# A change to a kernel

A Trainium2 kernel in raw Bass. Each change is traced through the code before it is run; then its result is given, and at the end why.

## The inputs

From the reference program:

~~~python
D_MODEL = 1024
BATCH = 1
SEQ = 1024
DEPTH = 1
HEAD_DIM = 64
ATT_GROUPS = ((128, 1), (512, 4), (2048, 16))
HEADS_PER_GROUP = 4
N_ATT_HEADS = HEADS_PER_GROUP * len(ATT_GROUPS)
ATT_WIDTH = N_ATT_HEADS * HEAD_DIM
ATT_MERGED = HEADS_PER_GROUP * HEAD_DIM
BLK = 128
POOL_WINDOWS = (2, 4, 8, 16)
POOL_GROUP_WIDTH = 3 * D_MODEL // 16
POOL_WIDTH = POOL_GROUP_WIDTH * len(POOL_WINDOWS)
D_FF = 4 * D_MODEL
N_IN = 3 * ATT_WIDTH + POOL_WIDTH + 2 * D_MODEL
NORM_EPS = 1e-6
ALIBI_MAX_BIAS = 8.0
GRID_W = 64
N_ATT_HEADS_2 = 8
ATT_HEAD_DIM = 64
D_ATT = N_ATT_HEADS_2 * ATT_HEAD_DIM
WIN_H_MAX = 8
WIN_W = 16
Q_BLOCK_W = 16
KV_BLOCK_W = Q_BLOCK_W + WIN_W
N_COL_BLOCKS = GRID_W // Q_BLOCK_W
D_REC = D_MODEL
N_REC_BLOCKS = 16
REC_BLOCK = D_REC // N_REC_BLOCKS
CONV_W = 4
LRU_C = 8.0
N_DIR = 2
D_FF_2 = 4 * D_MODEL
EPS = 1e-6
D_IN = 3 * D_ATT + 2 * D_REC + 2 * D_MODEL
SPLITS = [int(v) for v in np.cumsum([D_ATT, D_ATT, D_ATT, D_REC, D_REC, D_MODEL])]
def setup_inputs(seed=0):
    out = dict(first_inputs(seed))
    for name, value in second_inputs(seed + 1).items():
        if name != "x":
            out[name + "_2"] = value
    return out
def setup_inputs(seed=0):
    import zlib
    import numpy as np
    out = dict(_drawn_inputs(seed))
    spreads = {}
    factors = {'norm_mix_g': 4.162, 'norm_mlp_g': 3.072, 'rpb_2': 64.0, 'b_rg_a_2': 8.0, 'b_rg_i_2': 8.0}
    for name, (base, spread) in spreads.items():
        noise = np.random.default_rng([zlib.crc32(name.encode()), seed]).standard_normal(out[name].shape)
        drawn = base * np.exp(spread * noise) if base else spread * noise
        out[name] = __import__('jax').numpy.asarray(drawn.astype(out[name].dtype))
    for name, factor in factors.items():
        out[name] = (out[name] * factor).astype(out[name].dtype)
    return out
~~~

## The kernel

This version passes the check below. Parts that the changes do not touch are left out, as marked.

~~~python
from contextlib import ExitStack
import numpy as np
import concourse.bass as bass
from concourse import mybir
F32 = mybir.dt.float32
FR = mybir.dt.float32r
ALU = mybir.AluOpType
ACT = mybir.ActivationFunctionType
AXX = mybir.AxisListType.X
P = 128
S = 1024
D = 1024
KT = D // P
HC = 512
EPS = 1e-6
KB = 1024
# ... lines 17 to 19 left out
PW = 96
# ... lines 21 to 34 left out
AHEAD = 4
# ... lines 36 to 38 left out
SPLIT_NORM = {0: 0, 2: 1}
SPREADS = (1, 2, 4, 5, 6)
# ... lines 41 to 52 left out
def build(nc, xT, wstream, vecs, consts, mask2, bias2, outT, x2):
    ctx = ExitStack()
    with ctx:
# ... lines 56 to 65 left out
        a_hi = at("a_hi", [P, KT, S], A0, FR)
        a_lo = at("a_lo", [P, KT, S], A0 + 32 * KB, FR)
        b_hi = at("b_hi", [P, KT, S], B0, FR)
        b_lo = at("b_lo", [P, KT, S], B0 + 32 * KB, FR)
        res = at("res", [P, KT, S], G0)
        zt = at("zt", [P, 2, S], Z0)
# ... lines 72 to 74 left out
        sq = at("sq", [P, 2, S], T0)
        sqsum = at("sqsum", [P, S], T0 + 8 * KB)
        diag = at("diag", [P, KT, P], T0 + 12 * KB)
        sqsum_g = at("sqsum_g", [P, S], Z0)
# ... lines 79 to 132 left out
        ones = const("ones", [P, 128])
# ... lines 134 to 145 left out
        msg = const("msg", [P, 8])
# ... lines 147 to 151 left out
        assert off[0] <= nc.sbuf_usable_end, (off[0], nc.sbuf_usable_end)
        ps = [ctx.enter_context(nc.psum_tensor(f"ps{i}", [P, 2, HC], F32)) for i in range(2)]
        pa = ctx.enter_context(nc.psum_tensor("pa", [P, 4, HC], F32))
        def pair(t):
# ... lines 156 to 161 stand in the diff
        sems = {}
        def sem(name):
            if name not in sems:
                sems[name] = ctx.enter_context(nc.semaphore(name))
            return sems[name]
# ... lines 167 to 172 left out
        def load_unit(sp, u, slot, first=False):
            if not first:
                sp.wait_ge(s_wlo, u - 1)
            sp.dma_start(w_raw[:, slot:slot + 1], wstream[:, bass.ds(u, 1)]).then_inc(s_w[slot], 16)
        def split_hi(act, u, slot, half_u, t_free):
            act.wait_ge(s_w[slot], 16 * (half_u + 1))
            if t_free is not None:
                act.wait_ge(s_mm, t_free)
            nc.scalar.activation(w_hi[:, slot], w_raw[:, slot], ACT.Copy).then_inc(s_whi, 1)
        def split_lo(dve, u, slot, t_free):
            dve.wait_ge(s_whi, u + 1)
            if t_free is not None:
                dve.wait_ge(s_mm, t_free)
            nc.vector.tensor_tensor(w_lo[:, slot], w_raw[:, slot], w_hi[:, slot].bitcast(F32),
                                    ALU.subtract).then_inc(s_wlo, 1)
        def product(slot, out, xh, xl, k, first, last, kk=None, m=P, wofs=None, kp=P):
            kk = k if kk is None else kk
            wofs = kk * P if wofs is None else wofs
            mm = None
            for n, (w, x) in enumerate(((w_hi, xh), (w_hi, xl), (w_lo, xh))):
                for c in range(2):
                    mm = nc.tensor.matmul(out[0:m, c], w[0:kp, slot, wofs:wofs + m],
                                          x[0:kp, k, c * HC:(c + 1) * HC],
                                          start=first and n == 0, stop=last and n == 2)
            return mm
        def unit8(pe, u, slot, t, xh, xl, m=P, kp=P, nk=KT):
            pe.wait_ge(s_wlo, u + 1)
            mm = None
            for k in range(nk):
                mm = product(slot, pair(t), xh, xl, k, k == 0, k == nk - 1, m=m, kp=kp)
            mm.then_inc(s_mm, 1)
        @block.sync
        def _(sp):
            sp.dma_start(vec[:], vecs).then_inc(sem("s_const"), 16)
            sp.dma_start(cst[:], consts).then_inc(sem("s_const"), 16)
            for k in range(KT):
                sp.dma_start(res[:, k], xT[k * P:(k + 1) * P]).then_inc(sem(f"s_x{k}"), 16)
            load_unit(sp, 0, 0, True)
            load_unit(sp, 1, 1, True)
            def units(u0, u1):
                with sp.Fori(u0 // 2, u1 // 2) as i:
                    for slot in range(2):
                        load_unit(sp, 2 * i + slot, slot)
            def out_stage(b, src):
                st = STAGES[f"out{b}"]
                for n in range(KT):
                    if n >= 2:
                        sp.wait_ge(s_outD, st.d + n - 1)
                    else:
                        sp.wait_ge(sem(f"s_msplit{b}"), KT)
                    sp.dma_start(zt[:, n % 2], src[n * P:(n + 1) * P]).then_inc(sem(f"s_xr{b}{n % 2}"), 16)
                    load_unit(sp, st.u + n + 2, n % 2)
            units(2, STAGES["out1"].u + 2)
            out_stage(1, xT)
            units(STAGES["mlp1"].u + 2, STAGES["att2"].u + 2)
# ... lines 228 to 234 stand in the diff
            units(STAGES["mlp2"].u + 2, N_UNITS)
            for k in range(KT):
                sp.wait_ge(sem("s_nrm2"), k + 1)
                sp.dma_start(outT[k * P:(k + 1) * P], res[:, k]).then_inc(sem("s_done"), 16)
            sp.wait_ge(sem("s_done"), 16 * KT)
# ... lines 240 to 253 left out
        VB = {1: 2, 2: 4}
# ... lines 255 to 257 left out
        def unit_at(b, t):
            for m in range(AHEAD, 3 * NP_[b] + EXTRA):
                if (48 * (m + 1 - AHEAD) - 1) // FILL == t:
# ... lines 261 to 263 left out
        def _(pool):
            nc.gpsimd.memset(ones[:], 1.0).then_inc(sem("s_pc"), 1)
            nc.gpsimd.memset(mhalf[:], -0.5).then_inc(sem("s_pc"), 1)
            nc.gpsimd.memset(tick[:], 0.0).then_inc(sem("s_gsum"), 1)
            def norm_power(i):
# ... lines 269 to 282 stand in the diff
            for z in range(8):
                if z < 4:
                    pool.wait_ge(s_outA, STAGES["att1"].a + 3 * N_PAIR1 + z + 1)
                else:
                    pool.wait_ge(s_outA, STAGES["pool"].a + z - 3)
                if z:
                    pool.wait_ge(sem("s_pooled"), z)
                for lv in range(z // 2 + 1):
                    dst, src, shift = win[0:PW, lv % 2], win[0:PW, 1 - lv % 2], 1 << lv
                    if lv == 0:
                        nc.gpsimd.tensor_tensor(dst[:, PADL + 1:], res[0:PW, z, 1:], res[0:PW, z, 0:S - 1], ALU.add
                                                ).then_inc(sem("s_win"), 1)
                        ins = nc.gpsimd.tensor_tensor(dst[:, PADL:PADL + 1], res[0:PW, z, 0:1],
                                                      dst[:, PADL - 1:PADL], ALU.add)
                        nwin += 1
                    else:
                        ins = nc.gpsimd.tensor_tensor(dst[:, PADL:], src[:, PADL:], src[:, PADL - shift:SP_ - shift],
# ... lines 300 to 308 left out
            with pool.Fori(0, KT) as n:
                pool.wait_ge(s_outD, st.d + 2 * n + 2)
                nc.gpsimd.tensor_tensor(res[:, bass.ds(n, 1)], zt[:, 0:1], zt[:, 1:2], ALU.add).then_inc(sem("s_gsum"), 1)
# ... lines 312 to 315 left out
            pool.wait_ge(sem("s_msk"), 16)
# ... lines 317 to 327 left out
            def u_lo(c):
# ... lines 329 to 331 left out
                nc.gpsimd.tensor_tensor(ul[:], uc[:, c % 2], uh[:].bitcast(F32), ALU.subtract).then_inc(sem("s_ul"), 1)
# ... lines 333 to 343 left out
        def _(act):
            def square(n, k):
                if k == 0:
                    if n:
                        act.wait_ge(sem("s_stat"), n)
                elif k >= 3:
                    act.wait_ge(sem("s_sqs"), 7 * n + k - 2)
                nc.scalar.activation(sqsum[:] if k == 0 else sq[:, k % 2], res[:, k], ACT.Square
                                     ).then_inc(sem("s_sq"), 1)
            def copy_rb(n):
                act.wait_ge(sem("s_bc"), SPREADS[n])
                nc.scalar.activation(rb[:], pa[:, 2:4].rearrange("p c n -> p (c n)"), ACT.Copy
                                     ).then_inc(sem("s_rb"), 1)
# ... lines 357 to 363 stand in the diff
                    act.wait_ge(s, v)
                return nc.scalar.activation(dst, pair_flat(t), func, **kw)
            def attention(b):
                st = STAGES[f"att{b}"]
                vtok = vtok1 if b == 1 else vtok2
# ... lines 369 to 372 left out
                def unit_out(m):
# ... lines 374 to 378 left out
                    if m >= 3 * npair:
                        e = m - 3 * npair
                        if b == 1:
                            nc.scalar.activation(res[0:PW, e], pair_flat(t, PW), ACT.Copy).then_inc(s_outA, 1)
                            return
                        if e == 0:
                            act.wait_ge(s_vt, VB[b] * npair)
# ... lines 386 to 390 left out
                    if which == 0 and p >= 1:
                        act.wait_ge(s_vt, VB[b] * p)
# ... lines 393 to 402 left out
                    dst = qkv1[:, p % 2, which] if b == 1 else qk2[:, p % 2, which - 1]
                    kw = {}
                    func = ACT.Copy
                    if b == 2:
                        func = ACT.Identity
                        if which == 1:
                            dst = dst.rearrange("p (n r a) -> p n r a", n=4, a=16)
# ... lines 410 to 413 left out
                    else:
                        dil = DIL[p // 2]
                        if dil > 1:
                            dst = dst.rearrange("p (z l) -> p z l", z=dil)
# ... lines 418 to 420 left out
                    nc.scalar.activation(dst, src, func, **kw).then_inc(s_outA, 1)
                q8 = [hb[:, p:p + 1] for p in range(4)]
                def v_out(n):
                    p, bt = divmod(n, VB[b])
# ... lines 425 to 427 left out
                    nc.scalar.activation(vtok[:, p % 2, 4 * bt:4 * bt + 4].rearrange("p a c -> p (a c)"),
                                         pa[:, 2], ACT.Copy).then_inc(s_vev, 1)
# ... lines 430 to 434 left out
                def probs_out(j):
# ... lines 436 to 439 left out
                    nc.scalar.activation(pt[:, j % 2, 0:w], pa[:, 2, 0:w], ACT.Copy).then_inc(s_pt, 1)
                def o_out(c):
# ... lines 442 to 445 left out
                    src = pa[rows, 3]
                    if b == 1:
                        dil = DIL[p // 2]
                        dst = og[rows, p]
                        if dil > 1:
                            zc = dil // 2
                            dst = dst.rearrange("p (l z) -> p z l", z=dil)[:, zc * chunk:zc * chunk + zc]
                            src = src.rearrange("p (z l) -> p z l", z=zc)
                        else:
                            dst = dst[:, chunk * HC:(chunk + 1) * HC]
                        nc.scalar.activation(dst, src, ACT.Copy).then_inc(s_oev, 1)
# ... lines 457 to 459 left out
                    dst = o2[rows, p % 2, chunk * HC:(chunk + 1) * HC].rearrange("p (r n a) -> p n r a", n=4, a=16)
                    nc.scalar.activation(dst, src.rearrange("p (n r a) -> p n r a", n=4, a=16), ACT.Copy
                                         ).then_inc(s_oev, 1)
                def load_bias(p):
# ... lines 464 to 474 stand in the diff
                nt = npair * UNITS_PER_PAIR
                for t in range(nt + 2):
                    p, idx = divmod(t, UNITS_PER_PAIR)
                    if p + 1 < npair and V_STEP <= idx < V_STEP + VB[b]:
                        v_out(VB[b] * (p + 1) + idx - V_STEP)
# ... lines 480 to 485 left out
                    if b == 2 and p + 1 < npair and idx == 13:
                        load_bias(p + 1)
                    if unit_at(b, t) is not None:
# ... lines 489 to 494 left out
            def a2_hi(p):
                act.wait_ge(sem("s_oev2"), 4 * (p + 1))
                nc.scalar.activation(att2_hi[:, p], o2[:, p % 2], ACT.Copy).then_inc(sem("s_a2hi"), 1)
            act.wait_ge(sem("s_const"), 32)
            nc.scalar.activation(hb[:, 0:4], V("b_in", 0, 4), ACT.Copy, scale=0.125).then_inc(sem("s_hb"), 1)
            nc.scalar.activation(hb[:, 4:20], V("b_in", 28, 16), ACT.Copy, scale=0.5).then_inc(sem("s_hb"), 1)
            nc.scalar.activation(hb[:, 44:76], V("b_rg", 0, 32), ACT.Copy, scale=0.5).then_inc(sem("s_hb"), 1)
# ... lines 502 to 513 left out
            def row_out(n):
                st_, g = divmod(n, 3)
                act.wait_ge(sem("s_row"), n + 1)
                src = pa[0:4, 2 * (n % 2):2 * (n % 2) + 2].rearrange("p c n -> p (c n)")
                dst = (mrow if st_ == 0 else lrow)[:, g]
                dil = DIL[g]
                if dil > 1:
                    dst = dst.rearrange("p (l z) -> p z l", z=dil)
                    src = src.rearrange("p (z l) -> p z l", z=dil)
                nc.scalar.activation(dst, src, ACT.Copy).then_inc(sem("s_rowc"), 1)
            def z_out(z):
# ... lines 525 to 527 left out
                nc.scalar.activation(res[0:PW, z], pair_flat(t, PW), ACT.Copy).then_inc(s_outA, 1)
            def pool_hi(z):
                act.wait_ge(sem("s_pooled"), z + 1)
                nc.scalar.activation(b_hi[0:PW, z], res[0:PW, z], ACT.Copy).then_inc(sem("s_plhi"), 1)
            def mixed_hi(g):
# ... lines 533 to 535 left out
                for o in range(2):
                    nc.scalar.activation(b_hi[0:PW, 2 * g + o], group_out(g, o), ACT.Copy,
# ... lines 538 to 547 left out
            for a in range(2):
                act.wait_ge(sem("s_mgd"), 2 * (a + 1))
                nc.scalar.activation(att1_hi[:, a], mg[:, a], ACT.Copy).then_inc(sem("s_a1hi"), 1)
# ... lines 551 to 557 left out
            def gates(name, per, hb0=None, n0=0):
                st = STAGES[name]
                s_z = sem(f"s_z{name}")
                with act.Fori(0, KT - n0) as n:
                    for o in range(per):
# ... lines 563 to 565 left out
                        if o % 2 == 0:
# ... lines 567 to 573 left out
                            if hb0 is not None:
# ... lines 575 to 581 left out
            def out_stage(b):
# ... lines 583 to 585 left out
                for k in range(KT):
# ... lines 587 to 590 left out
                    nc.scalar.activation(a_hi[:, k], res[:, k], ACT.Copy, scale=0.5).then_inc(sem(f"s_mhi{b}"), 1)
# ... lines 592 to 598 left out
            def mlp(b):
                st = STAGES[f"mlp{b}"]
                s_sqr, s_hhi = sem(f"s_sqr{b}"), sem(f"s_hhi{b}")
                def hidden(u, t, d, h0, slot):
                    for j in range(4):
                        act.wait_ge(s_w[j % 2], 8 * (u + j + 2 - j % 2) + 16)
                        act.wait_ge(s_mm, t + j + 1)
                        nc.scalar.activation(w_hi[:, j % 2], w_raw[:, j % 2], ACT.Copy).then_inc(s_whi, 1)
                        act.wait_ge(s_outD, d + j + 1)
                        nc.scalar.activation(zt[:, j % 2], zt[:, j % 2], ACT.Square).then_inc(s_sqr, 1)
                        act.wait_ge(s_sqr, h0 + j + 1)
                        nc.scalar.activation(a_hi[:, 4 * slot + j], zt[:, j % 2], ACT.Copy).then_inc(s_hhi, 1)
                def down(u, t):
                    for j in range(4):
                        act.wait_ge(s_w[j % 2], 8 * (u + j + 2 - j % 2) + 16)
                        act.wait_ge(s_mm, t + 2 * j + 2)
                        nc.scalar.activation(w_hi[:, j % 2], w_raw[:, j % 2], ACT.Copy).then_inc(s_whi, 1)
# ... lines 616 to 625 left out
                for j in range(4):
                    u = st.u + 60 + j
                    if u + 2 < N_UNITS:
                        act.wait_ge(s_w[j % 2], 8 * (u + 2 - j % 2) + 16)
                        act.wait_ge(s_mm, st.t + 88 + 2 * j + 2)
                        nc.scalar.activation(w_hi[:, j % 2], w_raw[:, j % 2], ACT.Copy).then_inc(s_whi, 1)
# ... lines 632 to 664 left out
            def u_split(c):
# ... lines 666 to 668 left out
                nc.scalar.activation(uh[:], uc[:, c % 2], ACT.Copy).then_inc(sem("s_uh"), 1)
            def gate_t(c):
                return st.t + 1 + 6 * c + (2 if c < KT - 1 else 1)
            def gate_out(c, u):
# ... lines 673 to 697 left out
                nc.scalar.activation(warm[:], ones[:, 0:1], ACT.Tanh).then_inc(sem("s_warm"), 1)
# ... lines 699 to 707 left out
            for n, k in enumerate(REC_ORDER):
                act.wait_ge(sem("s_rec"), KT if n >= 3 else KT - 1)
                nc.scalar.activation(r_hi[:, k], rec[:, k], ACT.Copy).then_inc(sem("s_rhi"), 1)
            st = STAGES["mrg2"]
            with act.Fori(0, KT // 2) as i:
                for o in range(4):
                    t1 = st.t + 4 * i + o + 1
                    split_hi(act, st.u + 4 * i + o + 2, (st.u + o) % 2, (st.u + o + 2) // 2 + 2 * i, t1)
                    if o < 2:
# ... lines 717 to 719 left out
                        nc.scalar.activation(gate_b[:], hb[:, bass.ds(12 + n, 1)], ACT.Copy).then_inc(sem("s_gb2"), 1)
                        act.wait_ge(sem("s_gb2"), n + 1)
                        act.wait_ge(s_mm, t1)
                        nc.scalar.activation(zt[:, o], pair_flat(st.t + o), ACT.Tanh, scale=0.5, bias=gate_b[:]
# ... lines 724 to 727 left out
        def _(dve):
            def add_square(n, k):
# ... lines 730 to 734 left out
                nc.vector.tensor_tensor(sqsum[:], sqsum[:], sq[:, k % 2], ALU.add).then_inc(sem("s_sqs"), 1)
# ... lines 736 to 739 left out
            def rms(n):
                i = SPREADS[n] - 1
                dve.wait_ge(sem("s_stat"), n + 1)
                nc.vector.tensor_scalar(ms[:], pa[:, 0, 0:8], 1.0 / D, EPS, ALU.mult, ALU.add).then_inc(sem("s_ms"), 1)
# ... lines 744 to 762 stand in the diff
                link(nc.vector.tensor_scalar(rstd1[:], rstd[:], 1.0, None, ALU.mult))
                nc.vector.tensor_scalar(ms[:], msg[:], EPS, None, ALU.add).then_inc(sem("s_ms"), 1)
                spread_diag(diag_r, rstd1)
                dve.wait_ge(sem("s_rstd"), 4)
                dve.wait_ge(sem("s_diag"), 3)
# ... lines 768 to 773 stand in the diff
                                                   op0=ALU.mult, op1=ALU.mult).then_inc(sem("s_nrm1"), 1)
            def pooled(z):
                dve.wait_ge(sem("s_wsum"), z + 1)
                g = z // 2
                src, zz = win[0:PW, g % 2], res[0:PW, z]
                link(nc.vector.tensor_tensor(first16[0:PW], src[:, PADL:PADL + 16], invc[0:PW, g], ALU.mult))
                link(nc.vector.tensor_tensor(zz[:, 0:16], first16[0:PW], zz[:, 0:16], ALU.subtract))
                nc.vector.scalar_tensor_tensor(out=zz[:, 16:], in0=src[:, PADL + 16:], scalar=1.0 / WINDOWS[g],
                                               in1=zz[:, 16:], op0=ALU.mult, op1=ALU.subtract
# ... lines 783 to 785 left out
            def attention(b):
# ... lines 787 to 792 left out
                def add_max(j):
# ... lines 794 to 799 left out
                    sc = pa[:, j % 2, 0:w]
# ... lines 801 to 821 left out
                for m in range(AHEAD):
                    weights(m)
                for t in range(nt + 1):
# ... lines 825 to 829 left out
                    if unit_at(b, t) is not None:
# ... lines 831 to 837 left out
            def a2_lo(p):
                dve.wait_ge(sem("s_a2hi"), p + 1)
                nc.vector.tensor_tensor(att2_lo[:, p], o2[:, p % 2], att2_hi[:, p].bitcast(F32),
                                        ALU.subtract).then_inc(sem("s_a2lo"), 1)
            chain = sem("s_chain")
            nch = [0]
            def link(ins):
                nch[0] += 1
                ins.then_inc(chain, 1)
                dve.wait_ge(chain, nch[0])
            dve.wait_ge(sem("s_const"), 32)
            dve.wait_ge(sem("s_cl"), 2)
            link(nc.vector.tensor_tensor(gg[:], V("g_fin", 0, 8), V("g_ln1", 0, 8), ALU.mult))
            link(nc.vector.tensor_scalar(cl[:, 2], cl[:, 1], 2.0, None, ALU.add))
            link(nc.vector.reciprocal(cl[:, 3], cl[:, 2]))
            link(nc.vector.tensor_tensor(cl[:, 1], cl[:, 1], cl[:, 3], ALU.mult))
            link(nc.vector.tensor_tensor(cl[:, 2], cl[:, 1], cl[:, 1], ALU.mult))
            link(nc.vector.memset(cl[:, 3], 1.0 / 17))
            for i in range(7, -1, -1):
                link(nc.vector.tensor_tensor(cl[:, 3], cl[:, 3], cl[:, 2], ALU.mult))
                link(nc.vector.tensor_scalar(cl[:, 3], cl[:, 3], 1.0 / (2 * i + 1), None, ALU.add))
            link(nc.vector.tensor_tensor(cl[:, 3], cl[:, 3], cl[:, 1], ALU.mult))
            link(nc.vector.tensor_scalar(cl[:, 0], V("lam", 0, 16), -1.0, 0.0, ALU.mult, ALU.max))
            link(nc.vector.scalar_tensor_tensor(out=cl[:, 0], in0=cl[:, 3], scalar=2.0, in1=cl[:, 0],
                                                op0=ALU.mult, op1=ALU.add))
            link(nc.vector.tensor_scalar(cl[:, 4], cl[:, 0], -2.0, None, ALU.mult))
# ... lines 864 to 875 left out
            for g in range(3):
                nc.vector.tensor_tensor(mrow[:, g], mrow[:, g], mmin[:], ALU.subtract).then_inc(sem("s_rowd"), 1)
# ... lines 878 to 894 left out
            for a in range(2):
                for c in range(2):
                    cs = slice(c * HC, (c + 1) * HC)
                    for g in range(3):
                        dve.wait_ge(sem("s_bcm"), nb + 1)
                        bc = pa[:, nb % 4]
                        dst = mg[:, a, cs] if g == 0 else mgt[:, g - 1]
                        nb += 1
                        nc.vector.tensor_tensor(dst, og[:, 2 * g + a, cs], bc, ALU.mult).then_inc(sem("s_bcu"), 1)
# ... lines 904 to 908 left out
                        if g:
                            ins = nc.vector.tensor_tensor(mg[:, a, cs], mg[:, a, cs], mgt[:, g - 1], ALU.add)
# ... lines 911 to 915 left out
            for a in range(2):
                dve.wait_ge(sem("s_a1hi"), a + 1)
                nc.vector.tensor_tensor(att1_lo[:, a], mg[:, a], att1_hi[:, a].bitcast(F32),
                                        ALU.subtract).then_inc(sem("s_a1lo"), 1)
            weights(3)
            def pool_lo(z):
                dve.wait_ge(sem("s_plhi"), z + 1)
                nc.vector.tensor_tensor(b_lo[0:PW, z], res[0:PW, z], b_hi[0:PW, z].bitcast(F32),
                                        ALU.subtract).then_inc(sem("s_pllo"), 1)
            def mixed_lo(g):
                t = st.t + 4 + 2 * g
                weights(4 + g)
                for o in range(2):
                    dve.wait_ge(sem("s_pmhi"), 2 * g + o + 1)
                    nc.vector.scalar_tensor_tensor(
                        out=b_lo[0:PW, 2 * g + o], in0=group_out(g, o),
                        scalar=vec[0:PW, VEC["p_scale"] + 2 * g + o:VEC["p_scale"] + 2 * g + o + 1],
                        in1=b_hi[0:PW, 2 * g + o].bitcast(F32), op0=ALU.mult, op1=ALU.subtract).then_inc(s_outD, 1)
# ... lines 934 to 953 left out
            def out_stage(b):
# ... lines 955 to 960 left out
                for m in range(KT):
# ... lines 962 to 964 left out
                    nc.vector.tensor_tensor(res[:, m], pair_flat(st.t + m), zt[:, m % 2], ALU.add).then_inc(s_outD, 1)
# ... lines 966 to 972 left out
            def mlp(b):
                st = STAGES[f"mlp{b}"]
                s_hhi, s_hlo = sem(f"s_hhi{b}"), sem(f"s_hlo{b}")
                def hidden(u, t, tp, h0, slot):
                    for j in range(4):
# ... lines 978 to 983 left out
                        nc.vector.tensor_tensor(a_lo[:, 4 * slot + j], zt[:, j % 2], a_hi[:, 4 * slot + j].bitcast(F32),
                                                ALU.subtract).then_inc(s_hlo, 1)
# ... lines 986 to 1034 left out
            def conv(c):
# ... lines 1036 to 1038 left out
                dst = uc[:, c % 2]
                w = [V("conv_w", 8 * j + c) for j in range(4)]
                link(nc.vector.tensor_scalar(dst, ur[c % 2][:, 0:S], w[0], V("conv_b", c), ALU.mult, ALU.add))
                for j in (1, 2, 3):
                    ins = nc.vector.scalar_tensor_tensor(out=dst, in0=ur[c % 2][:, j:j + S], scalar=w[j], in1=dst,
                                                         op0=ALU.mult, op1=ALU.add)
                    if j < 3:
                        link(ins)
                ins.then_inc(sem("s_conv"), 1)
            def direction(c, d):
                a, i = th[:, 2 * d], th[:, 2 * d + 1]
                dve.wait_ge(sem("s_dec"), 2 * c + d + 1)
                link(nc.vector.scalar_tensor_tensor(out=i, in0=i, scalar=1.0, in1=uc[:, c % 2],
                                                    op0=ALU.add, op1=ALU.mult))
                dve.wait_ge(sem("s_root"), 2 * c + d + 1)
                link(nc.vector.scalar_tensor_tensor(out=tm[:, d], in0=a, scalar=1.0, in1=tm[:, d],
                                                    op0=ALU.add, op1=ALU.mult))
                link(nc.vector.scalar_tensor_tensor(out=i, in0=i, scalar=0.5, in1=tm[:, d],
# ... lines 1057 to 1068 left out
            def gelu(c):
                dve.wait_ge(sem("s_thr"), 3 * c + 3)
                link(nc.vector.scalar_tensor_tensor(out=gt[:], in0=gt[:], scalar=1.0, in1=y_in[:, c % 2],
# ... lines 1072 to 1107 left out
            for n, k in enumerate(REC_ORDER):
                dve.wait_ge(sem("s_rhi"), n + 1)
                nc.vector.tensor_tensor(r_lo[:, k], rec[:, k], r_hi[:, k].bitcast(F32), ALU.subtract
                                        ).then_inc(sem("s_rlo"), 1)
            st = STAGES["mrg2"]
            with dve.Fori(0, KT // 2) as i:
                for o in range(4):
                    t1 = st.t + 4 * i + o + 1
                    split_lo(dve, st.u + 4 * i + o + 2, (st.u + o) % 2, t1)
                    if o >= 2:
# ... lines 1118 to 1120 left out
                        nc.vector.scalar_tensor_tensor(out=zt[:, o - 2], in0=zt[:, o - 2], scalar=1.0,
# ... lines 1122 to 1124 left out
                        r = res[:, bass.ds(n, 1)].rearrange("p a b -> p (a b)")
                        nc.vector.tensor_tensor(r, r, zt[:, o - 2], ALU.add).then_inc(s_outD, 1)
            out_stage(2)
            mlp(2)
            rms(4)
            scale_tiles(4, V("g_lnf", 0, 8), "s_nrm2")
        @block.tensor
        def _(pe):
            def stats(n):
# ... lines 1134 to 1146 stand in the diff
                    mm = nc.tensor.matmul(pa[:, bank + c], ones[:], src[:, 4 * c:4 * c + 4].rearrange("p a n -> p (a n)"),
                                          start=True, stop=True)
                mm.then_inc(sem("s_bc"), 1)
            def enter(name):
                st = STAGES[name]
# ... lines 1152 to 1156 left out
            def attention(b):
                st = STAGES[f"att{b}"]
                n_norm = 0 if b == 1 else 2
# ... lines 1160 to 1166 left out
                def fill(m0, m1):
                    for i in range(m0, m1):
                        m, r = divmod(i, 48)
                        k, r = divmod(r, 6)
                        n, c = divmod(r, 2)
                        u, t = st.u + m, st.t + m
                        if k == 0 and r == 0:
                            pe.wait_ge(s_wlo, u + 1)
# ... lines 1175 to 1181 stand in the diff
                                              stop=(k == KT - 1 and n == 2))
                        if r == 5 and k == KT - 1:
                            mm.then_inc(s_mm, 1)
                def v_batch(n):
                    p, bt = divmod(n, VB[b])
# ... lines 1187 to 1189 left out
                    for a in range(4):
# ... lines 1191 to 1194 left out
                        mm = nc.tensor.transpose(pa[:, 2, a * P:(a + 1) * P], src, ident)
                    mm.then_inc(s_vt, 1)
                    batches[0] = n + 1
                def scores(j):
# ... lines 1199 to 1210 left out
                    if b == 1:
                        lhsT = q[:, i * P:(i + 1) * P]
                        rhs = k[:, (i + 1) * P - w:(i + 1) * P]
                        out = pa[:, j % 2, 0:w]
                    else:
# ... lines 1216 to 1219 left out
                        out = pa[:, j % 2, 0:w].rearrange("p (r c) -> p r c", c=32)
                    nc.tensor.matmul(out, lhsT, rhs, start=True, stop=True).then_inc(s_S, 1)
                def transpose_probs(j):
# ... lines 1223 to 1227 left out
                    for a in range(w // P):
                        mm = nc.tensor.transpose(pa[:, 2, a * P:(a + 1) * P], sm[:, j % 3, a * P:(a + 1) * P], ident)
                    mm.then_inc(s_T, 1)
                def values(j):
# ... lines 1232 to 1235 left out
                    if idx == 0:
                        pe.wait_ge(s_vev, VB[b] * (p + 1))
                    if idx % 4 == 0 and j >= 8:
                        pe.wait_ge(s_oev, j // 4 - 1)
                    for a in range(nb):
# ... lines 1241 to 1245 left out
                        mm = nc.tensor.matmul(pa[64 * hh:64 * hh + 64, 3, (i % 4) * P:(i % 4 + 1) * P],
                                              vtok[:, p % 2, blk, 64 * hh:64 * hh + 64],
                                              pt[:, j % 2, a * P:(a + 1) * P], start=(a == 0), stop=(a == nb - 1))
                    mm.then_inc(s_pv, 1)
                fill(0, 48 * 3)
                for n in range(VB[b]):
# ... lines 1252 to 1258 stand in the diff
                        scores(t)
                    if p + 1 < npair and V_STEP <= idx < V_STEP + VB[b]:
                        if t >= 2:
                            pe.wait_ge(s_pt, t - 1)
                        v_batch(VB[b] * (p + 1) + idx - V_STEP)
                    if t < nt:
                        fill(48 * AHEAD + FILL * t, 48 * AHEAD + FILL * (t + 1))
                    elif b == 1:
                        fill(48 * AHEAD + FILL * nt + 24 * (t - nt), 48 * AHEAD + FILL * nt + 24 * (t - nt + 1))
# ... lines 1268 to 1272 left out
            broadcast(0)
# ... lines 1274 to 1277 left out
            def rows(n):
# ... lines 1279 to 1282 left out
                for i in range(8):
                    mm = nc.tensor.matmul(pa[0:4, 2 * (n % 2) + i // 4, (i % 4) * P:(i % 4 + 1) * P],
                                          src[:, 32 * g + 4 * i:32 * g + 4 * i + 4], ident, start=True, stop=True)
                mm.then_inc(sem("s_row"), 1)
            def channels(z):
# ... lines 1288 to 1290 left out
                for k in range(KT):
                    mm = product((st.u + i) % 2, pair(st.t + i), a_hi, a_lo, k, k == 0, k == KT - 1, m=PW, wofs=k * P)
                    if k == KT - 1:
                        mm.then_inc(s_mm, 1)
                    if z == 7:
                        spread(4 + k)
            def spread(nb):
# ... lines 1298 to 1302 left out
                nc.tensor.matmul(pa[:, nb % 4], sel[:, a], lrow[:, g, c * HC:(c + 1) * HC],
# ... lines 1304 to 1311 left out
            for g in range(4):
                u, t = st.u + 4 + g, st.t + 4 + 2 * g
                pe.wait_ge(s_wlo, u + 1)
                for o in range(2):
# ... lines 1316 to 1319 left out
                    out = pa[:, 2 * o:2 * o + 2] if g % 2 else pair(t + o)
                    for k in range(2):
                        pe.wait_ge(sem("s_pllo"), 2 * g + k + 1)
                        mm = product(u % 2, out, b_hi, b_lo, 2 * g + k, k == 0, k == 1, m=PW, kp=PW,
                                     wofs=(2 * k + o) * PW)
                    mm.then_inc(s_mm, 1)
            st = enter("mrg1")
            with pe.Fori(0, KT) as n:
                u = st.u + 4 * n
                pe.wait_ge(s_outA, st.a + 2 * n)
                unit8(pe, u, 0, 0, a_hi, a_lo)
# ... lines 1331 to 1333 left out
                unit8(pe, u + 2, 0, 0, a_hi, a_lo)
                pe.wait_ge(s_outD, st.d + 2 * n + 1)
                unit8(pe, u + 3, 1, 1, b_hi, b_lo, kp=PW)
            def out_stage(b):
                st = enter(f"out{b}")
                for m in range(KT):
# ... lines 1340 to 1342 left out
                    for k in range(KT):
                        if m == 0:
                            pe.wait_ge(sem(f"s_msplit{b}"), k + 1)
                        mm = product(m % 2, pair(m), a_hi, a_lo, k, k == 0, k == KT - 1)
                    mm.then_inc(s_mm, 1)
            out_stage(1)
            def mlp(b):
                st = enter(f"mlp{b}")
                n_norm = 1 if b == 1 else 3
                s_hlo = sem(f"s_hlo{b}")
                def hidden(u, d, first=False):
                    for j in range(4):
# ... lines 1355 to 1357 left out
                        for k in range(KT):
                            if first and j == 0:
                                pe.wait_ge(sem(f"s_blo{b}"), k + 1)
                            mm = product(j % 2, pair(j), b_hi, b_lo, k, k == 0, k == KT - 1)
                        mm.then_inc(s_mm, 1)
                        if first and j == 0:
                            stats(n_norm)
                        if first and j == 1:
                            broadcast(SPREADS[n_norm] - 1)
                def down(u, d, h, slot):
                    pe.wait_ge(s_hlo, h)
                    for j in range(4):
                        pe.wait_ge(s_wlo, u + j + 1)
                        for o in range(2):
                            m = 2 * j + o
                            pe.wait_ge(s_outD, d + m - 1)
                            for k in range(4):
                                mm = product(j % 2, pair(m), a_hi, a_lo, 4 * slot + k, k == 0, k == 3,
                                             wofs=(2 * k + o) * P)
                            mm.then_inc(s_mm, 1)
                hidden(st.u, st.d, True)
                with pe.Fori(0, 3) as i:
                    for e in range(2):
                        hidden(st.u + 4 + 8 * e + 16 * i, st.d + 4 + 12 * e + 24 * i)
                        down(st.u + 8 + 8 * e + 16 * i, st.d + 8 + 12 * e + 24 * i, 4 + 4 * e + 8 * i, e)
                hidden(st.u + 52, st.d + 76)
                down(st.u + 56, st.d + 80, 28, 0)
# ... lines 1385 to 1392 stand in the diff
            for j in range(U_GAT0):
                pe.wait_ge(s_wlo, st.u + j + 1)
                for o in range(2):
                    if j:
                        pe.wait_ge(s_outD, st.d + o + 1)
                    for k in range(4):
                        mm = product((st.u + j) % 2, pair(st.t + 2 * j + o), att2_hi, att2_lo, k, k == 0, k == 3,
                                     wofs=(2 * k + o) * P)
                    mm.then_inc(s_mm, 1)
            st = enter("gatt")
            with pe.Fori(0, KT - 4) as n:
                pe.wait_ge(s_outA, st.a + n)
                unit8(pe, st.u + 2 * n, st.u % 2, 0, a_hi, a_lo)
# ... lines 1406 to 1409 left out
            def proj(c_out, u, t):
                if t - st.t >= 2:
                    pe.wait_ge(s_outA, st.a + t - st.t - 1)
                unit8(pe, u, u % 2, t, a_hi, a_lo)
            def gates(c, u, t):
                pe.wait_ge(s_wlo, u + 1)
                pe.wait_ge(sem("s_ul"), c + 1)
                for o in range(4):
                    pe.wait_ge(s_outA, st.a + t + o - st.t - 1)
                    mm = product(u % 2, pair(t + o), uh3, ul3, 0, True, True, wofs=o * P)
                    mm.then_inc(s_mm, 1)
# ... lines 1421 to 1431 left out
            with pe.Fori(0, KT // 2) as i:
                for o in range(2):
                    pe.wait_ge(s_outD, st.d + 2 * i + o - 1)
                    unit8(pe, st.u + 4 * i + o, (st.u + o) % 2, o, a_hi, a_lo)
# ... lines 1436 to 1442 left out
            broadcast(5)
# ... lines 1444 to 1598 left out
~~~

## The check

Each version is built for the chip and then run in the instruction-level simulator with its race detector on. The run must end, and the outputs must be finite and agree with the reference within bounds. A version can fail by a data race, a semaphore race, a deadlock, NaN or inf, wrong values, a read of memory that it has not written, or a refusal by the build. The simulator fills memory that was never written with NaN and refuses most reads of bytes that still belong to an earlier tile. The race detector takes semaphore waits and drains, with what follows from them, as order. Queue order serves between TensorE's matmuls and transposes, except in the row-tile case below; on another engine it does not order a compute instruction's write after an earlier compute instruction's read, whatever the distance. It also counts as data races, when nothing orders them, two engines on one PSUM bank and 32-partition quadrant, reads included; two matmuls from different row tiles of one tiling mode into one bank and quadrant; and two Pool instructions in which different Q7 cores both read or both write the same 16 partitions, the cores being counted from each operand's start partition. A wait on an engine's compute instruction covers its earlier compute instructions. Most reads of SBUF or PSUM bytes last written under another tensor's name are refused, padding included.

## Change 1, to the kernel above

~~~diff
--- before.py
+++ after.py
@@ -156,6 +156,8 @@
             return ps[t % 2]
         def pair_flat(t, n=P):
             return ps[t % 2][0:n].rearrange("p c n -> p (c n)")
+        def normed(k):
+            return (zt[:, 0], zt[:, 1], sq[:, 1], sqsum[:])[k % 4]
         def group_out(g, o):
             out = pa[0:PW, 2 * o:2 * o + 2] if g % 2 else ps[(STAGES["pool"].t + 4 + o) % 2][0:PW]
             return out.rearrange("p c n -> p (c n)")
@@ -228,7 +230,8 @@
             for k in range(KT):
                 sp.wait_ge(sem("s_nrm1"), k + 1)
                 sp.dma_start(x2[k * P:(k + 1) * P], res[:, k]).then_inc(sem("s_stored"), 16)
-            sp.wait_ge(sem("s_bc"), SPREADS[2])
+            sp.wait_ge(sem("s_nlo"), KT)
+            sp.wait_ge(sem("s_nle"), KT)
             sp.dma_start(msk[:], mask2).then_inc(sem("s_msk"), 16)
             units(STAGES["att2"].u + 2, STAGES["out2"].u + 2)
             out_stage(2, x2)
@@ -269,14 +272,15 @@
                 pool.wait_ge(sem("s_ms"), i + 1)
                 nc.gpsimd.tensor_tensor(rstd[:], ms[:], mhalf[:], ALU.pow).then_inc(sem("s_rstd"), 1)
             def norm_lo(n):
-                for k in range(KT):
+                for k in range(1, KT, 2):
                     pool.wait_ge(sem("s_nh"), KT * SPLIT_NORM[n] + k + 1)
-                    nc.gpsimd.tensor_tensor(a_lo[:, k], zt[:, k % 2], a_hi[:, k].bitcast(F32),
-                                            ALU.subtract).then_inc(sem("s_nl"), 1)
+                    nc.gpsimd.tensor_tensor(a_lo[:, k], normed(k), a_hi[:, k].bitcast(F32),
+                                            ALU.subtract).then_inc(sem("s_nlo"), 1)
             pool.wait_ge(sem("s_pc"), 2)
             norm_power(0)
             norm_lo(0)
-            pool.wait_ge(sem("s_nl"), KT)
+            pool.wait_ge(sem("s_nlo"), 4)
+            pool.wait_ge(sem("s_nle"), 4)
             nc.gpsimd.memset(win[:, :, 0:PADL], 0.0).then_inc(sem("s_win"), 1)
             pool.wait_ge(sem("s_win"), 1)
             nwin = 1
@@ -357,7 +361,7 @@
             def norm_hi(n):
                 for k in range(KT):
                     act.wait_ge(sem("s_nd"), KT * SPLIT_NORM[n] + k + 1)
-                    nc.scalar.activation(a_hi[:, k], zt[:, k % 2], ACT.Copy).then_inc(sem("s_nh"), 1)
+                    nc.scalar.activation(a_hi[:, k], normed(k), ACT.Copy).then_inc(sem("s_nh"), 1)
             def evac(t, dst, func=ACT.Copy, waits=(), **kw):
                 act.wait_ge(s_mm, t + 1)
                 for s, v in waits:
@@ -464,11 +468,11 @@
                     if p:
                         act.wait_ge(sem("s_bm"), UNITS_PER_PAIR * p)
                     act.dma_start(braw[:], bias2[p]).then_inc(sem("s_braw"), 16)
-                if b == 2:
-                    act.wait_ge(sem("s_stored"), 16 * KT)
-                    load_bias(0)
                 for m in range(3):
                     unit_out(m)
+                    if b == 2 and m == 1:
+                        act.wait_ge(sem("s_stored"), 16 * KT)
+                        load_bias(0)
                 for n in range(VB[b]):
                     v_out(n)
                 unit_out(3)
@@ -744,19 +748,26 @@
                 dve.wait_ge(sem("s_rstd"), i + 1)
                 spread_diag(diag, rstd)
             def scale_tiles(n, gain, inplace=None):
-                dve.wait_ge(sem("s_bc"), SPREADS[n])
+                dve.wait_ge(sem("s_bc"), SPREADS[n] - (n == 2))
                 bc = pa[:, 2:4].rearrange("p c n -> p (c n)")
+                def lo(k):
+                    dve.wait_ge(sem("s_nh"), KT * SPLIT_NORM[n] + k + 1)
+                    nc.vector.tensor_tensor(a_lo[:, k], normed(k), a_hi[:, k].bitcast(F32),
+                                            ALU.subtract).then_inc(sem("s_nle"), 1)
                 for k in range(KT):
-                    if inplace is None and k >= 2:
-                        dve.wait_ge(sem("s_nl"), KT * SPLIT_NORM[n] + k - 1)
-                    dst = zt[:, k % 2] if inplace is None else res[:, k]
+                    if inplace is None and k >= 4:
+                        dve.wait_ge(sem("s_nlo" if k % 2 else "s_nle"), 4 * SPLIT_NORM[n] + (k - 4) // 2 + 1)
+                    dst = normed(k) if inplace is None else res[:, k]
                     nc.vector.scalar_tensor_tensor(out=dst, in0=res[:, k], scalar=gain[:, k:k + 1], in1=bc,
                                                    op0=ALU.mult, op1=ALU.mult
                                                    ).then_inc(sem("s_nd") if inplace is None else sem(inplace), 1)
+                    if inplace is None and k % 2:
+                        lo(k - 1)
             def two_norms():
                 dve.wait_ge(sem("s_stat"), 3)
                 nc.vector.tensor_scalar(ms[:], pa[:, 0, 0:8], 1.0 / D, EPS, ALU.mult, ALU.add).then_inc(sem("s_ms"), 1)
-                link(nc.vector.tensor_scalar(msg[:], pa[:, 0, 8:16], 1.0 / D, None, ALU.mult))
+                dve.wait_ge(sem("s_statg"), 1)
+                link(nc.vector.tensor_scalar(msg[:], pa[:, 1, 0:8], 1.0 / D, None, ALU.mult))
                 dve.wait_ge(sem("s_rstd"), 3)
                 link(nc.vector.tensor_tensor(msg[:], msg[:], rstd[:], ALU.mult))
                 link(nc.vector.tensor_tensor(msg[:], msg[:], rstd[:], ALU.mult))
@@ -768,6 +779,7 @@
                 link(nc.vector.tensor_tensor(rstd1[:], rstd1[:], rstd[:], ALU.mult))
                 spread_diag(diag, rstd1)
                 scale_tiles(2, gg)
+                dve.wait_ge(sem("s_bc"), SPREADS[2])
                 bc = pa[:, 0:2].rearrange("p c n -> p (c n)")
                 for k in range(KT):
                     nc.vector.scalar_tensor_tensor(out=res[:, k], in0=res[:, k], scalar=V("g_fin", k), in1=bc,
@@ -1134,13 +1146,16 @@
                 if n == 0:
                     pe.wait_ge(sem("s_pc"), 1)
                 pe.wait_ge(sem("s_sqs"), 7 * (n + 1))
+                for i in range(8):
+                    mm = nc.tensor.matmul(pa[:, 0, i:i + 1], sqsum[:, i * P:(i + 1) * P], ones[:, 0:1],
+                                          start=True, stop=True)
+                mm.then_inc(sem("s_stat"), 1)
                 if n == 2:
                     pe.wait_ge(sem("s_sqgs"), 7)
-                for i in range(16 if n == 2 else 8):
-                    x = sqsum if i < 8 else sqsum_g
-                    mm = nc.tensor.matmul(pa[:, 0, i:i + 1], x[:, i % 8 * P:(i % 8 + 1) * P], ones[:, 0:1],
-                                          start=True, stop=True)
-                mm.then_inc(sem("s_stat"), 1)
+                    for i in range(8):
+                        mm = nc.tensor.matmul(pa[:, 1, i:i + 1], sqsum_g[:, i * P:(i + 1) * P], ones[:, 0:1],
+                                              start=True, stop=True)
+                    mm.then_inc(sem("s_statg"), 1)
             def broadcast(i, src=diag, bank=2):
                 pe.wait_ge(sem("s_diag"), i + 1)
                 for c in range(2):
@@ -1175,7 +1190,7 @@
                             if m >= 2:
                                 pe.wait_ge(s_outA, st.a + m - 1)
                         if m == 0 and r == 0:
-                            pe.wait_ge(sem("s_nl"), KT * SPLIT_NORM[n_norm] + k + 1)
+                            pe.wait_ge(sem("s_nlo" if k % 2 else "s_nle"), 4 * SPLIT_NORM[n_norm] + k // 2 + 1)
                         w, x = ((w_hi, a_hi), (w_hi, a_lo), (w_lo, a_hi))[n]
                         mm = nc.tensor.matmul(pair(t)[:, c], w[:, u % 2, k * P:(k + 1) * P],
                                               x[:, k, c * HC:(c + 1) * HC], start=(k == 0 and n == 0),
@@ -1252,7 +1267,7 @@
                     if n == 0:
                         pe.wait_ge(sem("s_nd"), KT * SPLIT_NORM[n_norm] + KT)
                     v_batch(n)
-                fill(48 * 3, 48 * AHEAD)
+                    fill(48 * 3 + 48 // VB[b] * n, 48 * 3 + 48 // VB[b] * (n + 1))
                 for t in range(nt + 2):
                     p, idx = divmod(t, UNITS_PER_PAIR)
                     if t < nt:
@@ -1385,8 +1400,8 @@
                 down(st.u + 60, st.d + 88, 32, 1)
             mlp(1)
             stats(2)
+            broadcast(3)
             broadcast(2, diag_r, 0)
-            broadcast(3)
             attention(2)
             st = enter("gat0")
             pe.wait_ge(sem("s_a2lo"), N_PAIR2)
~~~

### Trace

1. The hunks, in order.
- `normed(k)` cycles over `zt[:,0]`, `zt[:,1]`, `sq[:,1]`, `sqsum`.
- SP: the `msk` load waits `s_nlo` and `s_nle` at KT instead of `s_bc` 4.
- Pool `norm_lo` takes odd k only and increments `s_nlo`; before the `win` memset it waits 4 on both semaphores.
- ACT `norm_hi` reads `normed(k)`.
- ACT `load_bias(0)` and its `s_stored` wait move behind `unit_out(1)`.
- DVE `scale_tiles`: four rotating tiles, `lo(k)` for even k, and an `s_bc` wait one lower for n=2.
- `two_norms`: an `s_statg` wait, a read of `pa[:,1,0:8]`, and a later `s_bc` 4 wait.
- PE `stats`: the second sum goes to bank 1 with `s_statg`.
- PE `fill` waits by parity.
- The unit 3 fill is interleaved with the V batches.
- `broadcast(3)` now precedes `broadcast(2, diag_r, 0)`.

2. Addresses of the four tiles. `zt` is Z0 to Z0+8K. `sq[:,1]` is T0+4K to T0+8K, and `sqsum` is T0+8K to T0+12K. `diag` starts at T0+12K, so the four are disjoint from each other and from `diag`. Only `sqsum_g` (Z0 to Z0+4K), among the other tensors that norm 2 uses, lies on `zt[:,0]`.

3. First writes in norm 0. `rms(0)` waits `s_stat` 1, which PE raises after waiting `s_sqs` 7 and reading `sqsum`. All `add_square` reads of `sq[:,1]` are covered by that `s_sqs` 7, so the DVE write of `sq[:,1]` (k=2) and of `sqsum` (k=3) is ordered behind those reads.

4. The rotation by hand, n=0.
- k=0 and k=1 are written, then `lo(0)` waits `s_nh` 1. ACT raised that after `s_nd` 1, so the DVE read of its own tile goes through a semaphore.
- k=2 and k=3 are written, then `lo(2)` waits `s_nh` 3.
- k=4 waits `s_nle` 1 and reuses `zt[:,0]`. The ACT read is covered by `s_nh` 1 and the DVE read by `s_nle`.
- k=5 waits `s_nlo` 1, which is Pool's k=1, itself behind `s_nh` 2. `lo(4)` follows.
- k=6 waits `s_nle` 2; k=7 waits `s_nlo` 2, which is Pool's k=3. `lo(6)` follows.

Each semaphore ends at 4. For n=2 the base is 4 and k=7 waits `s_nlo` 6; both end at 8 = KT. No wait asks for a later increment, and each semaphore has one incrementing engine.

5. Does `fill` name the right counts? k=0 waits `s_nle` 1, k=1 `s_nlo` 1, k=6 `s_nle` 4, k=7 `s_nlo` 4; for n_norm=2 the last two are 8. These match step 4.

6. Norm 2 and `sqsum_g`. DVE must not write `zt[:,0]` while PE still reads `sqsum_g`, and `s_stat` 3, which now comes earlier, does not by itself cover those reads. `dve.wait_ge(sem("s_statg"), 1)` stands before `scale_tiles(2, gg)` and is raised by the last of those eight matmuls, so the reads are finished. `s_sqgs` 7 lies behind it too.

7. PSUM in `stats(2)`. DVE reads bank 0 after `s_stat` 3 while PE writes bank 1: different banks, so no collision. Bank 1 is read after `s_statg`. The first broadcast write to banks 0 and 1 waits `s_diag` 3 and follows the `s_diag` 4 wait on PE. Both DVE statistics reads precede the diag writes and are covered. Each one-column matmul has `start=True`; the Trainium skill's PSUM page says this clears bits and not data, so neighbouring columns keep their sums.

8. Broadcast order. Before norm 2, `s_bc` is 2. `broadcast(3)` waits `s_diag` 4, writes `pa[:,2:4]` and makes 3; `broadcast(2, ...)` writes `pa[:,0:2]` and makes 4. `scale_tiles(2)` waits 4-1=3 and reads banks 2 and 3, which is the right pair. The in-place loop waits 4 and reads banks 0 and 1. Could DVE need a broadcast before it makes diag 4? Between the two spreads it waits `s_rstd` 4 and its own `s_diag` 3, neither of which needs `s_bc`. No cycle there.

9. The `msk` load. Dropping `s_bc` 4 would leave the `diag_r` read open. SP first runs `sp.wait_ge(sem("s_nrm1"), k + 1)` up to 8, and those increments come after DVE's `s_bc` 4 wait, so that read is still covered. The new waits cover Pool and DVE reads of `sq[:,1]` and `sqsum`; ACT's reads are covered through `s_nh`. Pool must run `norm_lo(2)` before its `s_msk` wait. Lines 312 to 315 are left out and stand before that wait.

10. `win` memset. Pool waits 4 on both semaphores, so the ACT, DVE and Pool reads of the normalised tiles are finished.

11. Other overlays of T0 in attention. Evacuations wait on PE units, and unit 0 needs all eight lows, so they follow every read of `sq[:,1]` and `sqsum`. `braw` is now loaded after `unit_out(1)`, which, its `s_mm` wait being in unprinted lines, carries Pool's last read of `sqsum` as well. DMA-written buffers are thus better ordered than at the old position.

12. The moved `s_stored` wait. `unit_out(0)` and `unit_out(1)` now write their destinations while the x2 stores may still read `res`. Do the V buffer or `qk2[:,0,0]` lie in G0? Their addresses are in left-out lines. If they did, this would be a race; nothing printed shows it. The split placed just behind m=1 is consistent with either layout, so this stays the open risk.

13. Can that wait hang? `s_stored` needs SP, which needs `s_nrm1` 8, which needs DVE and `broadcast(2)`. PE issues that before attention. SP's later loads need `s_nlo` and `s_nle` 8, made by ACT `norm_hi`, Pool and DVE, all ahead of `unit_out(0)`. No cycle.

14. Interleaved fill. For b=1, VB=2: pieces 144 to 168 and 168 to 192. For b=2, VB=4: 12 each, 144 to 192. The total is unchanged. Unit 3 waits `s_outA` st.a+2, which ACT makes before any `v_out`. Its `s_wlo` wait needs the unit 3 high split, whose place on ACT is unprinted; by the two-slot pattern it belongs with `unit_out(1)`, also before `v_out`. The open group is in `ps[1]` while transposes write `pa[:,2]`, a different bank, so no bits are cleared. `v_batch(0)` still waits the last `s_nd`, protecting bank 2 from DVE's read of `bc`.

15. Operands. Pool's subtraction has SBUF operands only, and DVE's `lo` has two SBUF inputs starting at partition 0. Both are legal.

16. Weighing. The rotation, counts, broadcast order and PSUM banks all close. The riskiest new access is DVE's write of `zt[:,0]` over `sqsum_g`, closed by `dve.wait_ge(sem("s_statg"), 1)`. What remains is the unseen address of the first two attention-2 evacuations against `res`; if it fails, a data race there is the likely form. The forecast is a pass.

Verdict before the run: it passes the check (chance of passing: 72 in 100).

### Result

The version passed the check.

## Why change 1 passed

A near version failed with a data race:

~~~text
RaceCondition: Single-core race (core 0)
WRITE(msk_87) without proper synchronization with prior op READ(sqsum_59) which is Pool instruction #57, but this WRITE is only synchronized with Pool instructions through #55. The current op is SDMA packets on HWDGE queue of SP (qSPDynamicHW) engines 0,1,2,3,4,5,6,7,8,9,10,11,12,13,14,15 (#162 on engine 0).
Prior Instruction I-443 :  PL TensorTensor wait:S[s_nh]>=16 out=[dt.float32r@a_lo_50_set+7168:[[8192, 128], [1, 1024]]] in=[dt.float32@sqsum_59_set:[[1024, 128], [1, 1024]], dt.float32@a_hi_49_set+7168:[[8192, 128], [1, 1024]]] op=AluOpType.subtract  update:S[s_nlo]++1
[cut]
~~~

From that version to this one:

~~~diff
--- before.py
+++ after.py
@@ -231,5 +231,6 @@
                 sp.wait_ge(sem("s_nrm1"), k + 1)
                 sp.dma_start(x2[k * P:(k + 1) * P], res[:, k]).then_inc(sem("s_stored"), 16)
-            sp.wait_ge(sem("s_bc"), SPREADS[2])
+            sp.wait_ge(sem("s_nlo"), KT)
+            sp.wait_ge(sem("s_nle"), KT)
             sp.dma_start(msk[:], mask2).then_inc(sem("s_msk"), 16)
             units(STAGES["att2"].u + 2, STAGES["out2"].u + 2)
~~~

The riskiest spot is the `msk` load. `normed(k)` now puts tiles 3 and 7 in `sqsum`, and Pool reads them in `norm_lo`. The message shows that the `msk` write covers `sqsum` bytes.

In the near version SP waited for `s_nrm1` 8 and `s_bc` 4. Both lead back to DVE, whose last Pool wait in this norm is `s_nlo` 4+(7-4)//2+1 = 6, Pool's k=3. Pool's k=5 and k=7 stayed open. This fits the message: Pool is synchronized through #55, while the read is #57, with `s_nh` >= 16 and offset 7168, which is k=7.

`sp.wait_ge(sem("s_nlo"), KT)` waits for 8, Pool's k=7. Since that instruction waited for `s_nh` 16, ACT's last tile read is covered too. DVE's `lo(6)` was already before the `s_nrm1` increments, so the `s_nle` wait adds no needed order; a version without it is not run.

In the kernel before the change, Pool read only `zt[:, k % 2]`, so `s_bc` 4, after PE's `sqsum` reads, was enough.

The deciding rule comes from the check's terms and the message: a wait on an engine's compute instruction covers its earlier compute instructions, not its later ones. The Trainium skill agrees that engines are ordered only through semaphores.

On a chip. No chip run of this version is shown, and a pass in the simulator leaves that open.

The trace in hindsight. The forecast was right. Step 9 decided it: "The new waits cover Pool and DVE reads", and ACT's through `s_nh`. Its counts of 8, like step 4's 6 for k=7, recount correctly.

Step 16 named `zt[:, 0]` over `sqsum_g` as riskiest; the near version broke at `sqsum` under `msk`, whose address is left out.

Steps resting on unprinted lines: step 2's "Only `sqsum_g`", step 9's place of `norm_lo(2)`, steps 11 and 12 on buffer addresses, step 14's `ps[1]` (the parity of `st.t`) and its guess about the unit 3 high split. The pass settles, for the simulator, the step 12 doubt about `res` and the step 14 doubt about a hang.

To carry over. When a change moves an intermediate tile into scratch that a later DMA overwrites, check that the DMA's wait reaches the last read by each engine that now reads there; a wait on another engine's compute instruction covers that engine's earlier compute instructions and what it had itself waited for, not a third engine's later reads.
